# A change to a kernel

A Trainium2 kernel in raw Bass. Each change is traced through the code before it is run; then its result is given, and at the end why.

## The inputs

From the reference program:

~~~python
D_MODEL = 1024
BATCH = 1
SEQ = 256
DEPTH = 2
N_HEADS = 16
HEAD_DIM = D_MODEL // N_HEADS
MOBA_BLOCK = 256
MOBA_TOPK = 3
Q_CHUNK = 32
ROPE_THETA = 10000.0
RWKV_HEAD = 64
RWKV_HEADS = D_MODEL // RWKV_HEAD
DECAY_LORA = 64
AAA_LORA = 64
GATE_LORA = 128
LNX_EPS = 64e-5
D_FF = ((8 * D_MODEL // 3 + 127) // 128) * 128
CONV_WIDTH = 3
N_MIXERS = 2
N_ATTN_LAYERS = (DEPTH + N_MIXERS - 1) // N_MIXERS
N_RWKV_LAYERS = DEPTH // N_MIXERS
RMS_EPS = 1e-6
_first_inputs = first_inputs
_narrow_inputs = first_inputs
CHUNK = 64
Q_BLOCK = 128
MEM_LEN = 256
ROPE_THETA_2 = 500000.0
LN_EPS = 1e-5
DEEPNORM_ALPHA = (2.0 * DEPTH) ** 0.25
DEEPNORM_BETA = (8.0 * DEPTH) ** -0.25
DIFF_HEADS = 8
DIFF_HEAD_DIM = 64
DIFF_ROPE_DIM = DIFF_HEAD_DIM // 4
MLA_HEADS = 8
MLA_Q_RANK = 256
MLA_KV_RANK = 256
MLA_ROPE_DIM = 32
MLA_NOPE_DIM = 96
MLA_V_DIM = 128
IDX_HEADS = 16
IDX_DIM = 64
IDX_ROPE_DIM = IDX_DIM // 4
IDX_TOPK_MAX = 256
MEM_HEADS = 4
N_GROUPS = 4
EXPERTS_PER_GROUP = 4
def setup_inputs(seed=0):
    out = dict(first_inputs(seed))
    for name, value in second_inputs(seed + 1).items():
        if name != "x":
            out[name + "_2"] = value
    return out
def setup_inputs(seed=0):
    import zlib
    import numpy as np
    out = dict(_drawn_inputs(seed))
    spreads = {}
    factors = {'a_lambda_2': 8.0,
     'a_subln_g_2': 8.0,
     'b_q_norm_g_2': 8.0,
     'b_kv_norm_g_2': 8.0,
     'moe_b_group_2': 8.0,
     'moe_b_expert_2': 8.0}
    for name, (base, spread) in spreads.items():
        noise = np.random.default_rng([zlib.crc32(name.encode()), seed]).standard_normal(out[name].shape)
        drawn = base * np.exp(spread * noise) if base else spread * noise
        out[name] = jnp.asarray(drawn.astype(out[name].dtype))
    for name, factor in factors.items():
        out[name] = (out[name] * factor).astype(out[name].dtype)
    return out
~~~

## The kernel

This version passes the check below. Parts that the changes do not touch are left out, as marked.

~~~python
import math
from collections import namedtuple
from contextlib import ExitStack, contextmanager, nullcontext
import numpy as np
import concourse.bass as bass
from concourse import mybir
F32 = mybir.dt.float32
F32R = mybir.dt.float32r
I32 = mybir.dt.int32
ALU = mybir.AluOpType
ACT = mybir.ActivationFunctionType
AX = mybir.AxisListType.X
P = 128
SEQ = 256
D = 1024
T = SEQ // P
KD = D // P
COLS = 512
F_FF = ((8 * D // 3 + 127) // 128) * 128
FT = F_FF // P
# ... lines 21 to 31 left out
HEADS, HD = 16, 64
ALPHA = 4.0 ** 0.25
LN_EPS, RMS_EPS, LNX_EPS = 1e-5, 1e-6, 64e-5
# ... lines 35 to 43 left out
BLK = 2048
# ... lines 45 to 49 left out
    COL[_n] = _at
    _at += _w
# ... lines 52 to 58 stand in the diff
    def up(self, step=1, runs=1):
        self.count += step * runs
        return self.sem
    def at(self, n):
        return self.base + n
def build_program(nc, d, out):
    with ExitStack() as ctx:
        def sb(name, shape, dt=F32):
            return ctx.enter_context(nc.sbuf_tensor(name, shape, dt))
        ring = sb("ring", [P, SLOTS, UNIT])
        h = sb("h", [P, T, D])
        xT = sb("xT", [P, KD, SEQ])
        rows = sb("rows", [P, 2, D])
        ident = sb("ident", [P, P])
# ... lines 73 to 77 left out
        stat = sb("stat", [P, 128])
# ... lines 79 to 84 left out
        def open_part():
            space = ExitStack()
# ... lines 87 to 101 left out
        def bank(b):
            return ps[:, b, :]
        def blk(i):
            return span(i, i + 1)
        def fill(pe, n, b=7, x=None):
            x = ident[:] if x is None else x
            wide = x.rearrange("p (o f) -> p o f", o=1).broadcast_to([P, 2, P])
            for _ in range(n):
                pe.matmul(bank(b)[:, 0:2 * P].rearrange("p (o f) -> p o f", o=2), x, wide, start=True, stop=True, skip_group_check=True)
        def tok(i):
            return blk(i).rearrange("p (t f) -> p t f", t=T)
        def fm(i):
            return blk(i).rearrange("p (k s) -> p k s", k=KD)
        def col(name, i, n=1):
            return cols[:, COL[name] + i:COL[name] + i + n]
        signals = {}
        def sig(name):
            if name not in signals:
                signals[name] = Signal(ctx.enter_context(nc.semaphore(name)))
            return signals[name]
        end, running, open_block = {}, [], ExitStack()
# ... lines 123 to 133 left out
        def until(s, n=None):
            return s.sem, s.count if n is None else s.at(n)
        def link(eng, name, ins, step=1):
            s = sig(name)
            ins.then_inc(s.up(step), step)
            eng.wait_ge(s.sem, s.count)
# ... lines 140 to 174 left out
        def stream(block, n, ahead=None):
            first = pos["issued"]
# ... lines 177 to 189 left out
        def unit_done(j, signal):
            release[j] = signal.sem, signal.count
        def next_unit(n=1):
            pos["unit"] += n
            return pos["unit"] - n
        bn, mv = stat[:, 8:32].rearrange("p (t c s) -> p t c s", t=T, c=2), stat[:, 32:36].rearrange("p (t s) -> p t s", t=T)
# ... lines 196 to 201 stand in the diff
            row_stats(dve, t, c).then_inc(sig("dve_step").up(), 1)
        def scale_rows_by_parts(dve):
            rows_in = sig("rows_loaded")
            for bias in unscaled:
                dve.wait_ge(rows_in.sem, rows_in.base)
                for t in range(T):
                    link(dve, "dve_step", dve.tensor_tensor(h[:, t, :], h[:, t, :], rows[:, 0, :], ALU.mult))
# ... lines 209 to 211 left out
                        link(dve, "dve_step", dve.tensor_tensor(h[:, t, :], h[:, t, :], rows[:, 1, :], ALU.add))
# ... lines 213 to 217 left out
        ms, std, rstd, shift, warm = stat[:, 2:4], stat[:, 4:6], stat[:, 6:8], stat[:, 36:38], stat[:, 38:39]
# ... lines 219 to 221 left out
        def mean_squares(dve, x, first):
            if first:
                for t in range(T):
                    dve.wait_ge(sig(f"x_loaded{t}").sem, 16)
# ... lines 226 to 228 left out
            else:
                dve.wait_ge(*until(sig("dve_step")))
# ... lines 231 to 233 left out
            ms_ready = sig("mean_square")
            if x == "ln":
                dve.tensor_scalar(ms, var, LN_EPS, None, ALU.add).then_inc(ms_ready.up(), 1)
            else:
                link(dve, "dve_step", dve.tensor_tensor(ms, mean, mean, ALU.mult))
# ... lines 239 to 246 stand in the diff
            dve.wait_ge(root.sem, root.at(1))
            if norm.kind == "ln":
                link(dve, "dve_step", dve.reciprocal(rstd, std))
                dve.scalar_tensor_tensor(shift, mean, -1.0, rstd, ALU.mult, ALU.mult).then_inc(inv_ready.up(), 1)
            else:
                dve.reciprocal(rstd, std).then_inc(inv_ready.up(), 1)
                dve.wait_ge(inv_ready.sem, inv_ready.at(1))
            first, second = row_halves()
            for t, c in ((0, first), (0, second), (1, second)):
                if norm.kind == "ln":
                    ins = dve.tensor_scalar(h[:, t, c], h[:, t, c], mean[:, t:t + 1], rstd[:, t:t + 1], ALU.subtract, ALU.mult)
                else:
                    ins = dve.tensor_scalar(norm.src[:, t, c], h[:, t, c], rstd[:, t:t + 1], None, ALU.mult)
# ... lines 260 to 265 stand in the diff
            act.activation(std, ms, ACT.Sqrt).then_inc(root.up(), 1)
            act.wait_ge(inv_ready.sem, inv_ready.at(1))
            for c in row_halves()[:1]:
                if norm.kind == "ln":
                    ins = act.activation(h[:, 1, c], h[:, 1, c], ACT.Identity, bias=shift[:, 1:2], scale=rstd[:, 1:2])
                else:
                    ins = act.activation(norm.src[:, 1, c], h[:, 1, c], ACT.Copy, scale=rstd[:, 1:2])
                ins.then_inc(ready.up(), 1)
        def norm_pe(pe, norm, place, after):
            ready, tp = [sig("normed_dve"), sig("normed_act")], sig("transposed")
            for k in range(KD):
                for t in range(T):
                    if norm.kind != "rows" and k % 4 == 0:
                        done = ready[0] if t == 0 or k else ready[1]
                        pe.wait_ge(done.sem, done.at(1 if k == 0 else 2 + t))
                    if norm.kind == "rows" and t == 0:
                        for x in {0: ("early_rows", "act"), 2: ("rows", "dve")}.get(k, ()):
                            pe.wait_ge(*end[x])
                    ins = pe.transpose(place(k)[:, t * P:(t + 1) * P], norm.src[:, t, k * P:(k + 1) * P], ident[:])
                if k in after:
                    ins.then_inc(tp.up(after[k]), after[k])
# ... lines 287 to 292 stand in the diff
            return k + 1 if k < 4 else KD
        def gain_of(norm, k):
            return norm.gain if norm.gain.shape[-1] == 1 else norm.gain[:, k:k + 1]
        def from_rows(x, scale=None):
            return Norm("rows", scale, None, x, False)
        def norm_x_act(act, norm, xs, k):
            tp, made, high, split = sig("transposed"), sig("x_made"), sig("x_high"), sig("x_split")
            if norm.kind == "ln":
                for m in ((0, 1) if k == 0 else (k + 1,)):
                    if m < KD:
                        act.wait_ge(tp.sem, tp.at(split_turned(m)))
                        act.activation(xT[:, m, :], split_place(m), ACT.Identity, bias=norm.bias[:, m:m + 1], scale=norm.gain[:, m:m + 1]).then_inc(made.up(), 1)
                act.wait_ge(made.sem, made.at(k + 1))
                act.copy(xs[0][:, k, :], xT[:, k, :]).then_inc(high.up(), 1)
                return
            if norm.kind == "turned":
                used = sig("chunk_used")
                if k == 0:
                    act.wait_ge(*end["turned_rows"])
# ... lines 312 to 314 left out
                act.copy(xs[0][:, k, :], turned_place(k)).then_inc(high.up(), 1)
                return
            act.wait_ge(tp.sem, tp.at(split_turned(k)))
            if k >= 6:
                act.wait_ge(split.sem, split.at(k - 1))
            if norm.gain is None:
                act.copy(xs[0][:, k, :], split_place(k)).then_inc(high.up(), 1)
            else:
                act.activation(xs[0][:, k, :], split_place(k), ACT.Copy, scale=gain_of(norm, k)).then_inc(high.up(), 1)
        def norm_x_dve(dve, norm, xs, k):
# ... lines 325 to 328 left out
            elif norm.gain is None:
                ins = dve.tensor_tensor(xs[1][:, k, :], (turned_place if norm.kind == "turned" else split_place)(k), xs[0][:, k, :].bitcast(F32), ALU.subtract)
            else:
                ins = dve.scalar_tensor_tensor(xs[1][:, k, :], split_place(k), gain_of(norm, k), xs[0][:, k, :].bitcast(F32), ALU.mult, ALU.subtract)
            ins.then_inc(split.up(), 1)
# ... lines 334 to 342 stand in the diff
                tp, from_act, from_dve = sig("transposed"), sig("x_from_act"), sig("x_from_dve")
# ... lines 344 to 350 stand in the diff
                        else:
                            act.activation(xT[:, k, :], place(k), ACT.Identity, bias=bias[:, k:k + 1], scale=gain[:, k:k + 1]).then_inc(from_act.up(), 1)
# ... lines 353 to 372 stand in the diff
            with new_block() as block:
                ms_ready, root, inv_ready, rows_in, done = sig("mean_square"), sig("row_root"), sig("inverse_ready"), sig("rows_loaded"), sig("rows_done")
                centred = sig("centred")
                @block.scalar
                def _(act):
                    act.wait_ge(ms_ready.sem, ms_ready.at(1))
                    act.activation(std, ms, ACT.Sqrt).then_inc(root.up(), 1)
                @block.vector
                def _(dve):
                    mean_squares(dve, "ln", False)
                    dve.wait_ge(rows_in.sem, rows_in.base)
                    dve.wait_ge(*end["act"])
                    dve.scalar_tensor_tensor(h[:, 0, :], h[:, 0, :], mean[:, 0:1], rows[:, 0, :], ALU.subtract, ALU.mult).then_inc(centred.up(), 1)
                    dve.wait_ge(root.sem, root.at(1))
                    dve.reciprocal(rstd, std).then_inc(inv_ready.up(), 1)
                    dve.wait_ge(centred.sem, centred.at(1))
                    dve.wait_ge(inv_ready.sem, inv_ready.at(1))
                    dve.scalar_tensor_tensor(h[:, 0, :], h[:, 0, :], rstd[:, 0:1], rows[:, 1, :], ALU.mult, ALU.add).then_inc(done.up(), 1)
                    for f, c in enumerate(row_halves()):
                        dve.scalar_tensor_tensor(h[:, 1, c], h[:, 1, c], mean[:, 1:2], rows[:, 0, c], ALU.subtract, ALU.mult).then_inc(centred.up(), 1)
# ... lines 393 to 402 left out
        def transpose_all(pairs, scale=None, late=False):
            with new_block() as block:
                tp, free = sig("transposed"), [sig("act_evacuated"), sig("dve_evacuated")]
# ... lines 406 to 446 left out
            link(dve, "dve_step", dve.tensor_tensor(b[:, :, half:rot], v[:, :, 0:half], wide(sin[:, half:rot]), ALU.mult))
            return dve.tensor_tensor(v, a, b, ALU.add)
        PART = 1024
        def split_act(act, high, x, ready):
            act.copy(high, x).then_inc(ready.up(), 1)
# ... lines 452 to 458 left out
        def split_operands(bufs, width):
            close_part()
            with ExitStack() as space:
                opened[0] += 1
                yield [[space.enter_context(nc.sbuf_tensor(f"{name}_{x}{opened[0]}", shape, F32R))[:] for x in "hl"]
                       for name, shape in (("x", [P, KD, SEQ]), ("w", [P, bufs, width]))]
            open_part()
# ... lines 466 to 472 stand in the diff
                return ring[:, (j0 + q // KD) % SLOTS, (q % KD) * COLS:(q % KD + 1) * COLS]
            def evacuate(evac, q):
# ... lines 475 to 478 left out
            def _(act):
# ... lines 480 to 492 left out
                if "pe" in end and not carry:
                    act.wait_ge(*end["pe"])
# ... lines 495 to 517 left out
            def _(dve):
                def split_weights(q):
                    dve.wait_ge(high.sem, high.at(q + 1))
                    split_dve(dve, ws[1][:, q % BUFS, :], source(q), ws[0][:, q % BUFS, :]).then_inc(split.up(), 1)
# ... lines 522 to 526 left out
                for q in range(n):
                    if norm is not None and q < KD:
                        norm_x_dve(dve, norm, xs, q)
                    elif q < KD and q % 2 == 0 and not kept:
                        dve.wait_ge(x_high.sem, x_high.at(q // 2 + 1))
                        split_dve(dve, xs[1][:, q:q + 2, :], src[:, q:q + 2, :], xs[0][:, q:q + 2, :]).then_inc(x_split.up(), 1)
                    if norm is None or q:
                        split_weights(q)
                    if q % KD == KD - 1:
                        unit_done(j0 + q // KD, split)
# ... lines 537 to 543 stand in the diff
                return
            if norm.kind == "rows":
# ... lines 546 to 553 stand in the diff
                pe.wait_ge(x_split.sem, x_split.at(q + 1))
            elif q < KD and q % 2 == 0 and not kept:
# ... lines 556 to 562 stand in the diff
                used, evac, tail = sig("chunk_used"), sig("act_evacuated"), sig("rows_finished")
                rows_in = sig("rows_loaded")
                @block.tensor
                def _(pe):
# ... lines 567 to 571 left out
                    for q in range(apart):
                        u, k = q // KD, q % KD
                        chunk_ready(pe, q, norm, kept)
                        if (u >= 2 or carry) and k == 0:
                            pe.wait_ge(evac.sem, evac.at(T * (u - 1) + lead))
# ... lines 577 to 585 left out
                    if residual is not None:
                        for t in range(T):
# ... lines 588 to 591 left out
                            last.then_inc(tail.up(), 1)
                        fill(pe, 4)
                rows_free = end.get("dve")
                def load_rows(sp):
                    if row_src:
                        sp.wait_ge(*rows_free)
                    for i, r in enumerate(row_src):
                        sp.dma_start(rows[:, i, :], r.rearrange("(o f) -> o f", o=1).broadcast_to([P, D])).then_inc(rows_in.up(16), 16)
                def act_evac(act, u):
# ... lines 601 to 606 left out
                def dve_evac(dve, u, t):
                    if residual is not None:
                        if u < units - 1:
# ... lines 610 to 616 stand in the diff
                            dve.wait_ge(sig("rotary_loaded").sem, 32)
# ... lines 618 to 624 stand in the diff
                products = until(used)
                def finish(act):
                    act.wait_ge(*products)
                    for t in range(T):
                        act.copy(dest(units - 1, t), bank(T * ((units - 1) % 2) + t)).then_inc(evac.up(), 1)
# ... lines 630 to 635 stand in the diff
                    pe.wait_ge(free.sem, free.at(n + m // 2 - 3))
                for k in range(KD):
                    last = pe.matmul(bank((n + 3 + m // 2) % 4)[:, (m % 2) * SEQ:(m % 2 + 1) * SEQ], w[:, k, m * P:(m + 1) * P],
                                     src[:, k, :], start=(k == 0), stop=(k == KD - 1))
# ... lines 640 to 642 left out
        def project_features(src, dst, units=2, act_aside=None, dve_aside=None, norm=None, operands=None, later=False):
            j0 = next_unit(units)
            with nullcontext(operands) if operands else split_operands(BUFS, COLS) as (xs, ws), new_block() as block:
# ... lines 646 to 658 left out
                def act_evac(act, u):
# ... lines 660 to 685 left out
            def finish(act):
                act.wait_ge(*products)
                for n in range(2):
                    o = dst[:, 4 * (units - 1) + 2 * n:4 * (units - 1) + 2 * n + 2, :]
                    act.copy(o, bank(2 * ((units - 1) % 2) + n).rearrange("p (m s) -> p m s", m=2)).then_inc(evac.up(), 1)
            return finish
        def attention(maps, q, k, v, dv, o, scale, masked, work, diff=False, halves=False):
# ... lines 693 to 702 left out
            with new_block() as block:
# ... lines 704 to 740 left out
                def _(dve):
# ... lines 742 to 744 left out
                    for i in range(maps + MIX):
                        if i < maps:
# ... lines 747 to 750 left out
                            for t in range(T):
                                c = slice(at[t], at[t] + width[t])
                                if masked:
                                    dve.tensor_tensor_reduce(s_sb[:, b, c], bank(s_bank[i % ns])[:, c], mask[:, t, 0:width[t]], -scale, -MASKED, ALU.add, ALU.min,
                                                             accum_out=nmax[:, b, t:t + 1]).then_inc(s_out.up(), 1)
# ... lines 756 to 767 left out
                                link(dve, "dve_step", dve.tensor_scalar(rs[:, b, :], rs[:, b, :], nlam[:], None, ALU.mult))
# ... lines 769 to 850 left out
        def tables_dve(dve):
            def step(ins):
                link(dve, "dve_step", ins)
# ... lines 854 to 894 left out
            for t in range(T):
                for n, (c, s, half) in enumerate([(cosd, sind, DIFF_ROPE // 2), (cosr, sinr, MLA_ROPE // 2)]):
# ... lines 897 to 899 left out
                    dve.tensor_copy(c[:, t, half:2 * half], cs)
                    dve.tensor_scalar(s[:, t, 0:half], sn, -1.0, None, ALU.mult)
# ... lines 902 to 915 stand in the diff
                for u in range(n_units + 1):
                    order += [(u, c) for c in range(4) if u < n_units] + [(u - 1, c) for c in (4, 5) if u]
                number = {x: q for q, x in enumerate(order)}
# ... lines 919 to 927 left out
                with new_block() as block:
                    x_ready, high, split, used = (sig(x) for x in ("x_split", "weights_high", "weights_split", "chunk_used"))
                    biased, conv_ready, act_ready, hid_made, hid_high, hid_ready = (sig(x) for x in ("gate_biased", "conv_ready", "gate_active", "hidden_made", "hidden_high", "hidden_ready"))
                    rows_in, ahead_in, summed = sig("rows_loaded"), sig("ahead_loaded"), sig("rows_finished")
                    def wait_used(eng, u, c):
# ... lines 933 to 941 stand in the diff
                        for u, c in order:
                            pe.wait_ge(split.sem, split.at(number[u, c] + 1))
                            w = [chunk(part, u, c) for part in range(2)]
# ... lines 945 to 960 left out
                        pe.wait_ge(hid_ready.sem, hid_ready.at(n_units))
                        for t in range(T):
                            for n in range(2):
                                for c in (4, 5):
                                    mm = quarter(n_units - 1, c, t, n)
                                mm.then_inc(summed.up(), 1)
                        fill(pe, 4, 0)
                    @block.scalar
                    def _(act):
                        def split_chunk(u, c):
                            q = number[u, c]
                            if c == 0:
                                act.wait_ge(loaded[(j0 + u) % SLOTS].sem, 16 * ((j0 + u) // SLOTS + 1))
# ... lines 974 to 982 stand in the diff
                            act.dma_start(rows[:, n, :], r.rearrange("(o f) -> o f", o=1).broadcast_to([P, D])).then_inc(rows_in.up(16), 16)
                        for u in range(n_units + 1):
                            b = u % 2
                            if u < n_units:
# ... lines 987 to 996 left out
                                for f in range(2):
                                    ft = 2 * u + f
                                    act.activation(conv[:, b, f, :], g[:, f, :], ACT.Identity, bias=col("conv_b", layer * FT + ft),
                                                   scale=col("conv_w", (layer * 3 + 2) * FT + ft)).then_inc(biased.up(), 1)
# ... lines 1001 to 1009 left out
                        if ahead:
                            act.wait_ge(ahead_in.sem, ahead_in.count)
                        load_root(act)
                    @block.vector
                    def _(dve):
# ... lines 1015 to 1022 stand in the diff
                            b = u % 2
                            if u < n_units:
                                for c in range(4):
                                    if (u, c) not in EARLY:
                                        split_chunk(u, c)
# ... lines 1028 to 1042 left out
                            if u < n_units:
                                wait_used(dve, u, 3)
                                dve.wait_ge(act_ready.sem, act_ready.at(u + 1))
# ... lines 1046 to 1057 stand in the diff
            open_part()
        def first_attention():
            project(6, norm=split_norm("rms", col("norm_mix", 0, KD), z=tok(0), first=True), dest=lambda u, t: tok(u // 2)[:, t, (u % 2) * COLS:(u % 2 + 1) * COLS],
                    rotary=lambda u: (8, HD, 0, HD, cos0, sin0, blk(3)) if u < 4 else None)
# ... lines 1062 to 1068 left out
        def rwkv():
            BKs = span(3, 5).rearrange("p (m c w s) -> p m c w s", m=KD, c=NCH, w=2)
            UV = span(6, 8).rearrange("p (c g m v) -> p c g m v", c=NCH, g=2, m=KD)
            gT = fm(9)
# ... lines 1073 to 1080 stand in the diff
            g2, hidden = tails[1][:, 0:1024], tails[1][:, 1024:1792]
            hw, ha, hg = hidden[0:64, 0:256], hidden[0:64, 256:512], hidden[:, 512:768]
            def features(x):
# ... lines 1084 to 1094 left out
            root = mask.rearrange("p t s -> p (t s)")[0:HEADS, 0:SEQ]
# ... lines 1096 to 1103 left out
            W_HID, A_HID, G_HID, W_OUT, A_OUT, G_OUT, K_OUT, R_OUT, V_OUT, LAST = 0, 1, 2, 3, 7, 11, 15, 19, 23, 27
            with new_block() as block:
                mix_ready, mm, evac = [sig(f"mix_ready_{x}") for x in "wagkrv"], sig("product_ready"), sig("act_evacuated")
                c_in, g2_in = sig("small_loaded"), sig("gate_lora_loaded")
                kk_raw, kx_ready, sq, ss_mm, nrm, inv_ready, wide_mm, wide_used = (sig(x) for x in (
                    "kk_ready", "keys_scaled", "squares_ready", "scores_ready", "row_root", "inverse_ready", "spread_ready", "spread_used"))
                rk_ready, bonus_mm, cum_ready, diff_ready = sig("bonus_terms"), sig("transposed"), sig("cumsum_ready"), sig("cumsum_before")
                exp_ready, exp_used = sig("exps_ready"), sig("exps_used")
                @block.vector
# ... lines 1113 to 1126 stand in the diff
                    dve.wait_ge(evac.sem, evac.at(W_OUT + 4))
                    for m in range(KD):
# ... lines 1129 to 1135 left out
                    dve.tensor_tensor(sgm, cum, sgm, ALU.subtract).then_inc(diff_ready.up(), 1)
                    dve.wait_ge(evac.sem, evac.at(K_OUT + 4))
                    for m in range(KD):
                        dve.tensor_scalar(kk[:, m, :], kx[:, m, :], col("k_k", m), None, ALU.mult).then_inc(kk_raw.up(), 1)
# ... lines 1140 to 1143 left out
                    dve.reciprocal(rin, root).then_inc(inv_ready.up(), 1)
# ... lines 1145 to 1172 left out
                    dve.tensor_copy(bonus[:].rearrange("p c m -> p (c m)"), bank(4)[:, 0:NCH * KD]).then_inc(sig("dve_step").up(), 1)
# ... lines 1174 to 1186 left out
                    def up(n, wo, hid):
                        for f in range(4):
                            pe.wait_ge(evac.sem, evac.at(n + f - 3))
                            for m in range(2):
                                c = (2 * f + m) * P
                                last = pe.matmul(bank((n + 3 + f) % 4)[:, m * SEQ:(m + 1) * SEQ], wo[:, c:c + P], hid, start=True, stop=True)
                            last.then_inc(mm.up(), 1)
# ... lines 1194 to 1244 left out
                def _(act):
# ... lines 1246 to 1250 left out
                    def product(n):
# ... lines 1252 to 1255 left out
                    for n, dst, bias in ((W_OUT, sgm, "w0"), (A_OUT, ax, "a0")):
                        for f in range(4):
                            src = product(n + f)
# ... lines 1259 to 1264 left out
                    def copy_values(u):
                        for t in range(T):
                            src = product(V_OUT + 2 * u + t)
# ... lines 1268 to 1309 left out
            VY, NT_BANK, X_BANK, M_BANK, STEP_BANK = 0, 2, 4, 6, 7
# ... lines 1311 to 1336 left out
            with new_block() as block:
# ... lines 1338 to 1534 left out
                        act.wait_ge(sig("mean_square").sem, sig("mean_square").at(c + 1))
# ... lines 1536 to 1539 left out
                def _(dve):
                    def step(ins):
                        link(dve, "dve_step", ins)
# ... lines 1543 to 1593 left out
                    for c in range(NCH):
# ... lines 1595 to 1611 left out
                        dve.tensor_tensor(by_pair(Y), by_pair(Y), by_head(sm), ALU.subtract).then_inc(sig("centred").up(), 1)
# ... lines 1613 to 1619 left out
                        dve.tensor_scalar(stat[:, 16:24], sm, 1.0 / HD, LNX_EPS, ALU.mult, ALU.add).then_inc(sig("mean_square").up(), 1)
# ... lines 1621 to 1627 left out
                        dve.wait_ge(sig("row_root").sem, sig("row_root").at(c + 1))
                        step(dve.reciprocal(stat[:, 48:56], stat[:, 32:40]))
                        step(dve.tensor_tensor(by_pair(Y), by_pair(Y), by_head(stat[:, 48:56]), ALU.mult))
# ... lines 1631 to 1640 stand in the diff
                def _(sp):
                    wait(sp, "u_ready", NCH)
# ... lines 1643 to 1648 stand in the diff
        def final_norm_act(act, q):
            if q == 1:
                ms_ready, root = sig("mean_square"), sig("row_root")
                act.wait_ge(ms_ready.sem, ms_ready.at(1))
                act.activation(std, ms, ACT.Sqrt).then_inc(root.up(), 1)
        def final_norm_dve(dve, q):
            if q == 0:
                mean_squares(dve, "rms", False)
            if q == 2:
                root, rows_in = sig("row_root"), sig("rows_loaded")
                dve.wait_ge(root.sem, root.at(1))
# ... lines 1660 to 1671 left out
        def differential():
# ... lines 1673 to 1679 left out
            with new_block() as block:
                sq, ms, root = sig("squares_ready"), sig("mean_square"), sig("row_root")
# ... lines 1682 to 1699 left out
                    link(dve, "dve_step", dve.tensor_scalar(stat[:, 48:49], col("subln", 0), 1.0 - LAMBDA_INIT, None, ALU.mult))
# ... lines 1701 to 1705 left out
                        dve.tensor_tensor(x, x, r.broadcast_to([P, T, 4, P]), ALU.mult).then_inc(sig("dve_step").up(), 1)
# ... lines 1707 to 1716 left out
        def mixture(layer, gain, shift, store=None):
            row_src = (d["ln_g"][3 * layer + 2], d["ln_b"][3 * layer + 2])
# ... lines 1719 to 1722 left out
            space = ExitStack()
# ... lines 1724 to 1728 left out
            wide = space.enter_context(nc.sbuf_tensor(f"expert_inputs{layer}", [P, 2 * BLK], F32))[:]
# ... lines 1730 to 1738 left out
            bias, rank = w[:, 192:212], w[:, 212:216]
            sel, place = w[:, 224:256].rearrange("p (t g e) -> p t g e", t=T, g=4), w[:, 256:288]
# ... lines 1741 to 1743 left out
            hids = w[:, 1024:1152].rearrange("p (f s) -> p f s", f=2)
            put_w = blk(2)
            xs = [wide[:, b * BLK:(b + 1) * BLK].rearrange("p (k s) -> p k s", k=KD) for b in range(2)]
# ... lines 1747 to 1766 left out
            with new_block() as block:
                got, mm, e_in, e_out = sig("small_loaded"), sig("product_ready"), sig("max_ready"), sig("exps_ready")
                chosen, placed, known, high = sig("experts_chosen"), sig("tokens_placed"), sig("overflow_known"), sig("tokens_high")
                low, from_act, from_dve = sig("tokens_low"), sig("x_from_act"), sig("x_from_dve")
                gu, dn, summed, scaled, rows_in = sig("gate_up_done"), sig("down_done"), sig("experts_summed"), sig("rows_scaled"), sig("rows_loaded")
# ... lines 1772 to 1791 left out
                def at(i, u):
                    return i * EPG + u
# ... lines 1794 to 2055 left out
                    def step(ins):
                        link(dve, "dve_step", ins)
# ... lines 2058 to 2239 left out
                    def step(ins):
                        link(dve, "dve_step", ins)
# ... lines 2242 to 2310 left out
                        dve.tensor_scalar(mask[:, t, 0:hi - lo], left[:, lo:hi], TAKEN / 2, MASKED, ALU.is_gt, ALU.mult).then_inc(sig("dve_step").up(), 1)
# ... lines 2312 to 2503 left out
    before, upto = (s_ < t_).astype(f), (s_ <= t_).astype(f)
# ... lines 2505 to 2552 left out
~~~

## The check

Each version is built for the chip and then run in the instruction-level simulator with its race detector on. The run must end, and the outputs must be finite and agree with the reference within bounds. A version can fail by a data race, a semaphore race, a deadlock, NaN or inf, wrong values, a read of memory that it has not written, or a refusal by the build. The simulator fills memory that was never written with NaN and refuses most reads of bytes that still belong to an earlier tile. The race detector takes semaphore waits and drains, with what follows from them, as order. Queue order serves between TensorE's matmuls and transposes, except in the row-tile case below; on another engine it does not order a compute instruction's write after an earlier compute instruction's read, whatever the distance. It also counts as data races, when nothing orders them, two engines on one PSUM bank and 32-partition quadrant, reads included; two matmuls from different row tiles of one tiling mode into one bank and quadrant; and two Pool instructions in which different Q7 cores both read or both write the same 16 partitions, the cores being counted from each operand's start partition. A wait on an engine's compute instruction covers its earlier compute instructions. Most reads of SBUF or PSUM bytes last written under another tensor's name are refused, padding included.

## Change 1, to the kernel above

~~~diff
--- before.py
+++ after.py
@@ -52,7 +52,7 @@
 N_COLS = _at
 COL["ln_g"], COL["ln_b"] = 0, 6 * KD
 LN_COLS = 2 * 6 * KD
-Norm = namedtuple("Norm", "kind gain bias src first")
+Norm = namedtuple("Norm", "kind gain bias src first finish added busy", defaults=(None, None, ()))
 class Signal:
     def __init__(self, sem):
         self.sem, self.base, self.count = sem, 0, 0
@@ -196,6 +196,12 @@
         unscaled = []
         def row_stats(dve, t, c):
             return dve.bn_stats(bn[:, t, c, :], h[:, t, c * 512:(c + 1) * 512])
+        def add_rows_only(dve, t, c, product):
+            x = h[:, t, c * 512:(c + 1) * 512]
+            dve.tensor_tensor(x, x, product, ALU.add).then_inc(sig("rows_done").up(), 1)
+        def rows_left(order, busy, finish):
+            s = sig("rows_done")
+            end.update(finish=finish, busy=busy, added={x: (s.sem, s.count + n) for x, n in order.items()})
         def add_residual(dve, t, c, scale, product):
             x = h[:, t, c * 512:(c + 1) * 512]
             link(dve, "dve_step", dve.scalar_tensor_tensor(x, x, scale, product, ALU.mult, ALU.add))
@@ -239,8 +245,50 @@
                 dve.scalar_tensor_tensor(ms, ms, RMS_EPS, var, ALU.add, ALU.add).then_inc(ms_ready.up(), 1)
         def row_halves():
             return [slice(f * 512, (f + 1) * 512) for f in range(2)]
+        ss = stat[:, 8:12].rearrange("p (t c) -> p t c", t=T)
+        scaled_ident = blk(0)[:, 0:T * P].rearrange("p (t s) -> p t s", t=T)
+        def rms_act(act, norm, between=None):
+            sq, ms_ready, root = sig("row_stats"), sig("mean_square"), sig("row_root")
+            for t in range(T):
+                for c, f in enumerate(row_halves()):
+                    if not norm.first:
+                        act.wait_ge(*norm.added[t, c])
+                    elif c == 0:
+                        act.wait_ge(sig(f"x_loaded{t}").sem, 16)
+                    act.activation(blk(1)[:, (2 * t + c) * 512:(2 * t + c + 1) * 512], h[:, t, f], ACT.Square, accum_out=ss[:, t, c:c + 1]).then_inc(sq.up(), 1)
+                    if between is not None and t == 0 and c == 0:
+                        between()
+                act.wait_ge(ms_ready.sem, ms_ready.at(t + 1))
+                act.wait_ge(sq.sem, sq.at(2 * t + 2))
+                act.activation(std[:, t:t + 1], ss[:, t, 1:2], ACT.Sqrt, bias=ms[:, t:t + 1], scale=1.0 / D).then_inc(root.up(), 1)
+        def rms_dve(dve, norm, between=None):
+            sq, ms_ready, root, ready = sig("row_stats"), sig("mean_square"), sig("row_root"), sig("normed_dve")
+            for t in range(T):
+                if norm.finish is not None:
+                    norm.finish(dve, t)
+                dve.wait_ge(sq.sem, sq.at(2 * t + 1))
+                dve.tensor_scalar(ms[:, t:t + 1], ss[:, t, 0:1], 1.0 / D, RMS_EPS, ALU.mult, ALU.add).then_inc(ms_ready.up(), 1)
+                if between is not None and t == 0:
+                    between()
+                dve.wait_ge(root.sem, root.at(t + 1))
+                link(dve, "dve_step", dve.reciprocal(rstd[:, t:t + 1], std[:, t:t + 1]))
+                dve.tensor_scalar(scaled_ident[:, t, :], ident[:], rstd[:, t:t + 1], None, ALU.mult).then_inc(ready.up(), 1)
+        def rms_pe(pe, norm, place, bank_of, after):
+            ready, tp = sig("normed_dve"), sig("transposed")
+            late = [k for k in range(KD) if bank_of(k) in norm.busy]
+            for t in range(T):
+                pe.wait_ge(ready.sem, ready.at(t + 1))
+                for n, k in enumerate([k for k in range(KD) if k not in late] + late if t == 0 else range(KD)):
+                    if t == 0 and late and k == late[0]:
+                        pe.wait_ge(*norm.added[1, 1])
+                    ins = pe.matmul(place(k)[:, t * P:(t + 1) * P], h[:, t, k * P:(k + 1) * P], scaled_ident[:, t, :], start=True, stop=True, skip_group_check=True)
+                    if t and k in after:
+                        ins.then_inc(tp.up(after[k]), after[k])
         def norm_dve(dve, norm):
             if norm.kind in ("rows", "turned"):
+                return
+            if norm.kind == "rms":
+                rms_dve(dve, norm)
                 return
             root, inv_ready, ready = sig("row_root"), sig("inverse_ready"), sig("normed_dve")
             mean_squares(dve, norm.kind, norm.first)
@@ -260,6 +308,9 @@
                 ins.then_inc(ready.up(), 1)
         def norm_act(act, norm):
             if norm.kind in ("rows", "turned"):
+                return
+            if norm.kind == "rms":
+                rms_act(act, norm)
                 return
             ms_ready, root, inv_ready, ready = sig("mean_square"), sig("row_root"), sig("inverse_ready"), sig("normed_act")
             act.wait_ge(ms_ready.sem, ms_ready.at(1))
@@ -287,6 +338,8 @@
         def split_place(k):
             return bank(2 + k)[:, 0:SEQ] if k < 6 else bank(k)[:, SEQ:2 * SEQ]
         SPLIT_AFTER = {0: 1, 1: 1, 2: 1, 3: 1, 7: 4}
+        def split_bank(k):
+            return 2 + k if k < 6 else k
         def turned_place(k):
             return bank(4 + k % 4)[:, k // 4 * SEQ:(k // 4 + 1) * SEQ]
         def split_turned(k):
@@ -334,9 +387,12 @@
         def split_norm(kind, gain, bias=None, z=None, first=False):
             if kind == "ln":
                 unscaled.append(bias is not None)
-            return Norm(kind, gain, bias, z if kind == "rms" else h, first)
+            if first or kind == "ln":
+                return Norm(kind, gain, bias, h, first)
+            return Norm(kind, gain, None, h, False, end["finish"], end["added"], end["busy"])
         def norm(kind, gain, bias=None, z=None, fills=(3, 4)):
-            norm = Norm(kind, gain, bias, z if kind == "rms" else h, False)
+            norm = split_norm(kind, gain, bias)
+            unscaled.clear()
             def place(k):
                 return bank(k // 2)[:, (k % 2) * SEQ:(k % 2 + 1) * SEQ]
             with new_block() as block:
@@ -344,7 +400,7 @@
                 @block.scalar
                 def _(act):
                     norm_act(act, norm)
-                    for k in (0, 1, 4, 5):
+                    for k in range(KD) if bias is None else (0, 1, 4, 5):
                         act.wait_ge(tp.sem, tp.at((k | 1) + 1))
                         if bias is None:
                             act.activation(xT[:, k, :], place(k), ACT.Copy, scale=gain[:, k:k + 1]).then_inc(from_act.up(), 1)
@@ -353,20 +409,19 @@
                 @block.vector
                 def _(dve):
                     norm_dve(dve, norm)
-                    for k in (2, 3, 6, 7):
+                    for k in () if bias is None else (2, 3, 6, 7):
                         dve.wait_ge(tp.sem, tp.at((k | 1) + 1))
-                        if bias is None:
-                            ins = dve.tensor_scalar(xT[:, k, :], place(k), gain[:, k:k + 1], None, ALU.mult)
-                        else:
-                            ins = dve.tensor_scalar(xT[:, k, :], place(k), gain[:, k:k + 1], bias[:, k:k + 1], ALU.mult, ALU.add)
-                        ins.then_inc(from_dve.up(), 1)
+                        dve.tensor_scalar(xT[:, k, :], place(k), gain[:, k:k + 1], bias[:, k:k + 1], ALU.mult, ALU.add).then_inc(from_dve.up(), 1)
                 @block.tensor
                 def _(pe):
                     fill(pe, fills[0], end["bank"])
-                    norm_pe(pe, norm, place, {1: 2, 3: 2, 5: 2, 7: 2})
+                    if kind == "rms":
+                        rms_pe(pe, norm, place, lambda k: k // 2, {1: 2, 3: 2, 5: 2, 7: 2})
+                    else:
+                        norm_pe(pe, norm, place, {1: 2, 3: 2, 5: 2, 7: 2})
                     fill(pe, fills[1])
             end.update(act=until(from_act), dve=until(from_dve))
-            end["features"] = [until((from_act, from_dve)[k // 2 % 2], k // 4 * 2 + k % 2 + 1) for k in range(KD)]
+            end["features"] = [until(from_act, k + 1) if bias is None else until((from_act, from_dve)[k // 2 % 2], k // 4 * 2 + k % 2 + 1) for k in range(KD)]
             if kind != "rms":
                 unscaled.append(bias is not None)
         def norm_out(store):
@@ -466,7 +521,7 @@
         BUFS, FIRST_FILL = 4, 9
         TURN_AT = 12
         EVAC_AT = BUFS - 1
-        def split_projection(block, j0, units, src, xs, ws, act_evac, dve_evac, act_first=None, act_between=None, dve_between=None, norm=None, kept=False, carry=None, later=False):
+        def split_projection(block, j0, units, src, xs, ws, act_evac, dve_evac, act_first=None, act_between=None, dve_between=None, norm=None, kept=False, carry=None, later=False, rows_later=False):
             x_high, x_split, high, split, used = (sig(x) for x in ("x_high", "x_split", "weights_high", "weights_split", "chunk_used"))
             n = KD * units
             def source(q):
@@ -537,7 +592,7 @@
                     if dve_between is not None:
                         dve_between(dve, q)
                     evacuate(lambda u, k: dve_evac(dve, u, k // 2) if k in (0, 2) else None, q)
-                for t in range(T):
+                for t in () if rows_later else range(T):
                     dve_evac(dve, units - 1, t)
         def open_rows(pe, norm):
             if norm is None or norm.kind == "turned":
@@ -546,8 +601,11 @@
                 norm_pe(pe, norm, split_place, SPLIT_AFTER)
             else:
                 fill(pe, FIRST_FILL if norm.first else 3, end["bank"])
-                norm_pe(pe, norm, split_place, SPLIT_AFTER)
-                fill(pe, 1 if norm.first else 2, 0)
+                if norm.kind == "rms":
+                    rms_pe(pe, norm, split_place, split_bank, SPLIT_AFTER)
+                else:
+                    norm_pe(pe, norm, split_place, SPLIT_AFTER)
+                fill(pe, 0 if norm.first else 2, 0)
         def chunk_ready(pe, q, norm, kept=False):
             x_split, split = sig("x_split"), sig("weights_split")
             if norm is not None and q < KD:
@@ -556,7 +614,7 @@
                 pe.wait_ge(x_split.sem, x_split.at(q // 2 + 1))
             pe.wait_ge(split.sem, split.at(q + 1))
         def project(units, dest=None, src=None, rotary=None, residual=None, row_src=(), loads_due=None, norm=None, act_aside=None, dve_aside=None, operands=None, kept=False, carry=None, later=False, turn=None):
-            lead = T if carry else 0
+            lead, plain = T if carry else 0, residual == 1.0
             src = xT if src is None else src
             j0 = next_unit(units)
             with nullcontext(operands) if operands else split_operands(BUFS, COLS) as (xs, ws), new_block() as block:
@@ -610,7 +668,10 @@
                             dve.wait_ge(used.sem, used.at(KD * (u + 1)))
                         else:
                             dve.wait_ge(tail.sem, tail.at(t + 1))
-                        add_residual(dve, t, u, residual, bank(T * (u % 2) + t))
+                        if plain:
+                            add_rows_only(dve, t, u, bank(T * (u % 2) + t))
+                        else:
+                            add_residual(dve, t, u, residual, bank(T * (u % 2) + t))
                     elif rotary is not None and rotary(u) is not None:
                         heads, dh, at, rot, cos, sin, tmp = rotary(u)
                         if j0 == 0 and u == 0:
@@ -618,7 +679,7 @@
                         dve.wait_ge(evac.sem, evac.at(lead + T * u + t + 1))
                         link(dve, "dve_step", rope(dve, dest(u, t), heads, dh, at, rot, cos[:, t, :], sin[:, t, :], tmp))
                         end["turned"] = until(sig("dve_step"))
-                split_projection(block, j0, units, src, xs, ws, act_evac, dve_evac, act_between=act_aside, dve_between=dve_aside, norm=norm, kept=kept, carry=carry, later=later)
+                split_projection(block, j0, units, src, xs, ws, act_evac, dve_evac, act_between=act_aside, dve_between=dve_aside, norm=norm, kept=kept, carry=carry, later=later, rows_later=plain)
                 stream(block, units if loads_due is None else loads_due, first_loads if j0 == 0 else load_rows)
             if residual is None:
                 end.update(pe=until(used), act=until(evac), dve=until(sig("weights_split")))
@@ -630,6 +691,12 @@
                 return finish
             else:
                 end.update(pe=until(tail), dve=until(sig("dve_step")), bank=7)
+                if plain:
+                    ends = [until(tail, t + 1) for t in range(T)]
+                    def finish_rows(dve, t):
+                        dve.wait_ge(*ends[t])
+                        add_rows_only(dve, t, units - 1, bank(T * ((units - 1) % 2) + t))
+                    rows_left({(0, 0): -1, (1, 0): 0, (0, 1): 1, (1, 1): 2}, (T * ((units - 1) % 2) + 1,), finish_rows)
         def project_fm(pe, w, src, n, out_bank, free):
             for m in range(4):
                 if m % 2 == 0 and n + m // 2 >= 4:
@@ -902,14 +969,16 @@
                     dve.tensor_copy(s[:, t, half:2 * half], sn)
                     yield
         def ffn_stage(n_units, layer, norm, row_src=(), ahead=()):
-            j0 = next_unit(n_units)
+            j0, last = next_unit(n_units), bool(row_src)
             close_part()
             close_part()
             bufs = 4
             with ExitStack() as space:
                 def parts_of(name, shape):
                     return [space.enter_context(nc.sbuf_tensor(f"{name}_{x}{layer}", shape, F32R))[:] for x in "hl"]
-                xs, ws, hids = parts_of("ffn_x", [P, KD, SEQ]), parts_of("ffn_w", [P, bufs, PART]), parts_of("ffn_hid", [P, 2, 2, SEQ])
+                xs = parts_of("ffn_x", [P, KD, SEQ])
+                both = space.enter_context(nc.sbuf_tensor(f"ffn_w{layer}", [P, bufs, 2, PART], F32R))
+                ws, hids = [both[:, :, part, :] for part in range(2)], parts_of("ffn_hid", [P, 2, 2, SEQ])
                 act_out = blk(0)[:, 0:1024].rearrange("p (b f s) -> p b f s", b=2, f=2)
                 conv = blk(0)[:, 1024:2048].rearrange("p (b f s) -> p b f s", b=2, f=2)
                 order = []
@@ -933,9 +1002,7 @@
                         eng.wait_ge(used.sem, used.at(number[u, c] + 1))
                     @block.tensor
                     def _(pe):
-                        fill(pe, 3, end["bank"])
-                        norm_pe(pe, norm, split_place, SPLIT_AFTER)
-                        fill(pe, 4, 0)
+                        rms_pe(pe, norm, split_place, split_bank, SPLIT_AFTER)
                         def quarter(u, c, t, n):
                             return three(pe, bank(4 + 2 * t + n), [x[:, u % 2, c - 4, t * P:(t + 1) * P] for x in hids], [chunk(part, u, c)[:, n * 512:(n + 1) * 512] for part in range(2)],
                                          u == 0 and c == 4, u == n_units - 1 and c == 5)
@@ -974,9 +1041,7 @@
                             if q >= bufs:
                                 act.wait_ge(used.sem, used.at(q - bufs + 1))
                             split_act(act, chunk(0, u, c), source(u, c), high)
-                        act.wait_ge(*end["pe"])
-                        split_chunk(0, 0)
-                        norm_act(act, norm)
+                        rms_act(act, norm, lambda: split_chunk(0, 0))
                         for k in range(KD):
                             norm_x_act(act, norm, xs, k)
                         for n, r in enumerate(row_src):
@@ -1015,8 +1080,7 @@
                         def split_chunk(u, c):
                             dve.wait_ge(high.sem, high.at(number[u, c] + 1))
                             split_dve(dve, chunk(1, u, c), source(u, c), chunk(0, u, c)).then_inc(split.up(), 1)
-                        norm_dve(dve, norm)
-                        split_chunk(0, 0)
+                        rms_dve(dve, norm, lambda: split_chunk(0, 0))
                         for k in range(KD):
                             norm_x_dve(dve, norm, xs, k)
                         for u in range(n_units + 1):
@@ -1046,12 +1110,19 @@
                                 dve.tensor_tensor(act_out[:, b], act_out[:, b], up, ALU.mult).then_inc(hid_made.up(), 1)
                                 dve.wait_ge(hid_high.sem, hid_high.at(u + 1))
                                 split_dve(dve, hids[1][:, b], act_out[:, b], hids[0][:, b]).then_inc(hid_ready.up(), 1)
-                        for t in range(T):
+                        for t in range(T) if last else ():
                             for c in range(2):
                                 dve.wait_ge(summed.sem, summed.at(2 * t + c + 1))
                                 add_residual(dve, t, c, 1.0, bank(4 + 2 * t + c))
                     stream(block, n_units)
                 end.update(pe=until(summed), dve=until(sig("dve_step")), bank=0)
+                if not last:
+                    ends = {(t, c): until(summed, 2 * t + c + 1) for t in range(T) for c in range(2)}
+                    def finish_rows(dve, t):
+                        for c in range(2):
+                            dve.wait_ge(*ends[t, c])
+                            add_rows_only(dve, t, c, bank(4 + 2 * t + c))
+                    rows_left({(t, c): 2 * t + c + 1 for t in range(T) for c in range(2)}, (6, 7), finish_rows)
                 if ahead:
                     end.update(rows=until(ahead_in), early_rows=until(ahead_in), act=until(sig("hidden_high")))
             open_part()
@@ -1073,8 +1144,8 @@
             sgm, xx = fm(4), fm(0)
             kx, ax, rx = fm(8), fm(2), fm(5)
             pc = stat[:, 64:96].rearrange("p (m c) -> p m c", m=KD)
-            norm("rms", col("norm_mix", KD, KD), z=tok(0))
-            j0 = next_unit(7)
+            norm("rms", col("norm_mix", KD, KD), fills=(0, 3))
+            j0, features_in = next_unit(7), end["features"]
             tails = [ring[:, (j0 + i) % SLOTS, 2 * BLK:3 * BLK] for i in range(SLOTS)]
             spare = tails[2]
             ARs = [tails[i].rearrange("p (m c w s) -> p m c w s", m=KD, c=NCH // 2, w=2) for i in (3, 0)]
@@ -1113,14 +1184,15 @@
                 def _(dve):
                     def step(ins):
                         link(dve, "dve_step", ins)
-                    for x in ("act", "dve"):
-                        dve.wait_ge(*end[x])
-                    link(dve, "dve_step", dve.tensor_tensor(xx[:, :, 1:SEQ], xT[:, :, 0:SEQ - 1], xT[:, :, 1:SEQ], ALU.subtract))
-                    link(dve, "dve_step", dve.tensor_scalar(xx[:, :, 0:1], xT[:, :, 0:1], -1.0, None, ALU.mult))
                     for n, x in enumerate("wagkrv"):
                         if x == "v":
                             dve.wait_ge(mm.sem, mm.at(A_HID + 1))
                         for k in range(KD):
+                            if n == 0 and k in (0, 2, 4):
+                                g = slice(k, KD if k == 4 else k + 2)
+                                dve.wait_ge(*features_in[g.stop - 1])
+                                dve.tensor_tensor(xx[:, g, 1:SEQ], xT[:, g, 0:SEQ - 1], xT[:, g, 1:SEQ], ALU.subtract)
+                                step(dve.tensor_scalar(xx[:, g, 0:1], xT[:, g, 0:1], -1.0, None, ALU.mult))
                             dve.scalar_tensor_tensor(mixes[x][:, k, :], xx[:, k, :], col("mu", mu_of[x] * KD + k), xT[:, k, :], ALU.mult, ALU.add).then_inc(mix_ready[n].up(), 1)
                     dve.wait_ge(mix_ready[5].sem, mix_ready[5].at(KD))
                     dve.wait_ge(c_in.sem, c_in.at(64))
@@ -1631,10 +1703,6 @@
                         step(dve.tensor_tensor(Y, Y, lnx[0], ALU.mult))
                         dve.tensor_tensor(Z, Y, W2, ALU.add).then_inc(n["z_ready"].up(), 1)
                     gate(NCH - 1)
-                    for t in range(T):
-                        for u in range(2):
-                            dve.wait_ge(out_done.sem, out_done.at(T * t + u + 1))
-                            add_residual(dve, t, u, 1.0, bank(OUT_BANK + 2 * t + u))
                 first = pos["issued"]
                 pos["issued"] = first + 3
                 @block.sync
@@ -1643,6 +1711,12 @@
                     for j in range(first, first + 3):
                         load(sp, j)
             end.update(pe=until(out_done), dve=until(sig("dve_step")), bank=6)
+            ends = {(t, u): until(out_done, T * t + u + 1) for t in range(T) for u in range(2)}
+            def finish_rows(dve, t):
+                for u in range(2):
+                    dve.wait_ge(*ends[t, u])
+                    add_rows_only(dve, t, u, bank(OUT_BANK + 2 * t + u))
+            rows_left({(t, u): 2 * t + u + 1 for t in range(T) for u in range(2)}, (OUT_BANK + 2, OUT_BANK + 3), finish_rows)
         memK, memV = fm(0), tok(1)
         def ln_cols(i):
             return col("ln_g", i * KD, KD), col("ln_b", i * KD, KD)
~~~

### Trace

1. Hunks in order.
- `Norm` gains `finish added busy`.
- `add_rows_only` and `rows_left`: adds into `h` counted on `rows_done`, with absolute targets stored in `end`.
- `ss` (stat 8:12), `scaled_ident` (blk(0) columns 0:256), `rms_act`, `rms_dve`, `rms_pe`; early returns in `norm_dve` and `norm_act`.
- `split_bank`.
- `split_norm` takes finish, added and busy from `end`; `norm` calls it and then clears `unscaled`; for rms ACT makes all eight `xT` slices, and `end["features"]` becomes `until(from_act, k + 1)`.
- `split_projection` gets `rows_later`; `open_rows` uses `rms_pe`; `project` gets `plain` and `finish_rows`.
- `ffn_stage`: weights interleaved as `both` [P, 4, 2, 1024]; fills and the `end["pe"]` wait removed; final adds postponed unless `last`.
- `rwkv`: per-group waits on `features_in` replace the waits on `end["act"]` and `end["dve"]`; final adds postponed.

2. Are the `rows_done` targets right? In `project` with two units, unit 0 gives two adds inside the block, so `s.count - 1` and `s.count` name (0,0) and (1,0). The later `finish_rows` gives (0,1) as count+1 and (1,1) as count+2. The mapping `{(0, 0): -1, (1, 0): 0, (0, 1): 1, (1, 1): 2}` agrees. In `ffn_stage` and `rwkv` all four adds come later in order t, c, giving 1, 2, 3, 4 = `2 * t + c + 1`. These agree too.

3. Can ACT and DVE deadlock in the rms chain? For t=0, DVE runs `finish(0)`, then waits `sq.at(1)`. ACT's first square waits `added[0, 0]`, which `finish(0)` or the earlier block supplies. DVE makes `ms`, signals 1; ACT squares (0,1), waits ms 1 and sq 2, and signals root 1. DVE then makes rstd and `scaled_ident[:, 0]` and signals ready 1. For t=1 the values are sq 3, ms 2, sq 4, root 2, ready 2. PE's extra wait on `norm.added[1, 1]` is met by `finish(1)`, which does not need PE's transposes. The chain ends.

4. Is the statistic right? `ms` holds ss0/1024 + eps; Sqrt takes ss1 * (1/1024) + `ms`, then the reciprocal. That is the rms over 1024 columns. The bias and the accumulator are [P, 1] columns of `stat`; the square outputs are four disjoint 512-column pieces of blk(1). PE computes h.T times a diagonal of rstd, so each token's column carries its own factor.

5. Do PE's reads of `h` follow the adds? Ready t+1 follows root t+1, which follows both squares of row t, each of which waited for its add. Ordered for both rows.

6. PSUM against the pending adds: for project, busy is bank T*(1)+1 = 3. Bank 2 is read by `finish(0)` before ready 1. Bank 3 holds k=1 in `split_bank`; it is moved late behind `added[1, 1]`. For the ffn, banks 4 and 5 are read by `finish(0)`, and 6 and 7 are declared busy. With `norm`'s place in banks 0 to 3 nothing meets them; its closing `fill(pe, fills[1])` uses bank 7, after ready 2, which follows the (1,1) add. No conflict stands here.

7. `ffn_stage` drops `act.wait_ge(*end["pe"])` before `split_chunk(0, 0)`. Without it nothing here makes ACT wait for the last unit 1 products of the preceding projection, which may still read its split operands. Chunk 0 lies 16 to 24 KiB above the ffn base (two 8 KiB `ffn_x` tensors first). Whether that meets the old `w_` tensors depends on what two `close_part()` calls free, which is left out. This stays undecided and carries no weight.

8. `rwkv` next. `norm("rms", ..., fills=(0, 3))` runs `rms_pe` with `after = {1: 2, 3: 2, 5: 2, 7: 2}`. PE does t=0, k=0..7, then t=1, k=0..7; in the t=1 pass `transposed` rises to 2 after k=1, 4 after k=3, 6 after k=5, 8 after k=7. Every t=1 matmul reads `scaled_ident[:, 1, :]`, which is blk(0) columns 128:256.

9. ACT for k=0 and 1 waits `tp.at((k | 1) + 1)` = 2, writes `xT[:, 0]` and `xT[:, 1]`, and brings `from_act` to 2. At that value PE is known to have finished only t=1, k=0 and 1.

10. The DVE loop in the next block: at n=0, k=0, g = slice(0, 2), it waits `features_in[1]`, which is `from_act` 2. It then writes `xx[:, 0:2, 1:SEQ]`. Where is `xx`? `xx = fm(0)`, and `fm(i)` is `blk(i).rearrange("p (k s) -> p k s", k=KD)`, so `xx[:, 0, :]` is blk(0) columns 0:256: exactly `scaled_ident`.

11. Is there an order between that write and PE's reads at t=1, k=2..7? DVE's last knowledge of PE comes through `from_act` 2, hence `transposed` 2. The six remaining matmuls read columns 128:256 later, and their completions are seen only at `from_act` 3, 5 and 7. Before, the removed loop `for x in ("act", "dve"): dve.wait_ge(*end[x])` waited for all of the norm's evacuations. No printed line takes its place: the DVE body opens with `step` and goes straight into the loop. The block opener is left out, but the old code needed those explicit waits at this same boundary, so blocks do not appear to join the engines. The Trainium skill's overview page says engines run in parallel and meet only through semaphores.

12. Would another access hide it? `scaled_ident[:, 0, :]` is safe, since its readers come before the t=1 pass. Group 2:4 writes columns 512:1024, clear of the diagonal. Only the first group overlaps, but both engines touch the same columns on every partition, and DVE writes them.

13. The rest of that loop: `tensor_tensor` has no increment, but `step` on the following `tensor_scalar` waits for a later DVE instruction and so covers it. The `xT` slices are covered by the group waits. The `unscaled.clear()` in `norm` cannot be judged for ln without the unseen callers; for rms nothing printed is pending.

14. Weighing: steps 7 and 13 leave open points on unseen lines. Steps 8 to 11 give an unordered pair in printed code: a DVE write of `xx[:, 0, :]` against PE reads of `scaled_ident[:, 1, :]` for k=2..7. The missing order holds on every schedule, and the race detector should report it before the values are compared. The forecast is a data race in SBUF at the start of the `rwkv` mix.

Verdict before the run: it fails with a data race (chance of passing: 6 in 100).

### Result

The version failed with a data race.

~~~text
RaceCondition: Single-core race (core 0)
WRITE(arena0_0) without proper synchronization with prior op READ(arena0_0) which is PE instruction #1950, but this WRITE is only synchronized with PE instructions through #1944.
Prior Instruction I-3729 :  PE Matmult out=[dt.float32@ps_set+1920:[[4096, 128], [1, 128]]] in=[dt.float32@arena0_0_set+128:[[6144, 128], [1, 128]], dt.float32@h_set+1920:[[2048, 128], [1, 128]]] start_tensor_calc=True stop_tensor_calc=True tile_size=(128, 128) tile_position=(0, 0)  update:S[transposed]+=2
Current Instruction I-3736 : DVE TensorTensor wait:S[x_from_act]>=2 out=[dt.float32@arena0_0_set+1:[[6144, 128], [256, 2], [1, 255]]] in=[dt.float32@xT_set:[[2048, 128], [256, 2], [1, 255]], dt.float32@xT_set+1:[[2048, 128], [256, 2], [1, 255]]] op=AluOpType.subtract 
~~~

## Trying a fix

Step 11 found this: the WRITE is `xx[:, 0:2, 1:SEQ]`, which waits for `x_from_act` 2; the READ is the k=7 matmul (`h_set+1920`) on `scaled_ident[:, 1, :]` (`arena0_0_set+128`). The first group needs the norm's final `transposed` count.

~~~diff
--- before.py
+++ after.py
@@ -1146,5 +1146,5 @@
             pc = stat[:, 64:96].rearrange("p (m c) -> p m c", m=KD)
             norm("rms", col("norm_mix", KD, KD), fills=(0, 3))
-            j0, features_in = next_unit(7), end["features"]
+            j0, features_in, scales_read = next_unit(7), end["features"], until(sig("transposed"))
             tails = [ring[:, (j0 + i) % SLOTS, 2 * BLK:3 * BLK] for i in range(SLOTS)]
             spare = tails[2]
@@ -1191,4 +1191,6 @@
                             if n == 0 and k in (0, 2, 4):
                                 g = slice(k, KD if k == 4 else k + 2)
+                                if k == 0:
+                                    dve.wait_ge(*scales_read)
                                 dve.wait_ge(*features_in[g.stop - 1])
                                 dve.tensor_tensor(xx[:, g, 1:SEQ], xT[:, g, 0:SEQ - 1], xT[:, g, 1:SEQ], ALU.subtract)
~~~

The captured count is reached by the k=7 matmul of the second row pass, so every read of `scaled_ident` precedes the first write of `xx`. The group waits on ACT stay. Later increments of `transposed` come from PE after the counted ones, so they should not race. The main risk is a hidden second fault: the postponed adds of `rwkv` and the following `ffn_stage`, with left-out buffers, have not yet run. Chance of passing: 60 in 100.

The patched version failed with a data race.

~~~text
PsumBankConflict: PSUM bank conflict (core 0): PE WRITE(ps) and the earlier Activation READ(ps) both use PSUM bank 3, partitions 0-31, and nothing orders them: the earlier instruction is Activation instruction #293 and engine PE is only synchronized with Activation instructions through #287. Two engines may not access one 2048-byte PSUM bank within the same 32-partition quadrant at the same time, reads included and whether or not their bytes overlap (here partitions 0-127 on Activation and 0-63 on PE): the bank is one single-ported RAM per partition and the hardware does not arbitrate. On trn2 the NEFF runs to completion and NRT reports TRAINIUM_NC_ERROR_TYPE_PSUM_COLLISION (NRT_EXEC_COMPLETED_WITH_ERR, code 1004), a colliding read can return corrupted data and a colliding Activation or DVE write is mostly dropped; measured for every pairing of a PE write, an Activation read or write and a DVE read or write in one block, clean across quadrants and across banks. Order the two with a semaphore wait, or put them on different banks. (neuron-cc's scheduler fences such pairs, in a pass con
~~~

### A second try, on top of the first

The first fault is gone; another one that it hid now shows. The message, cut after "in a pass con", sets Activation #293 reading bank 3 against a PE write to partitions 0-63, with PE knowing ACT through #287. In `norm`, bank 3 holds k=6 and 7, and #287 to #293 fits the second to the eighth `xT` copy. The change's `features_in` waits let DVE signal `mix_ready` after `from_act` 2; the 64-row product (likely `W_HID` in bank 3) thus may start while ACT still reads k=7. The removed `end["act"]` wait covered PE through DVE. PE itself needs `from_act` at `KD`. The end of `norm` is chosen because `rwkv`'s first product line is left out; the wait there covers banks 0 to 3.

~~~diff
--- before.py
+++ after.py
@@ -421,4 +421,6 @@
                         norm_pe(pe, norm, place, {1: 2, 3: 2, 5: 2, 7: 2})
                     fill(pe, fills[1])
+                    if kind == "rms":
+                        pe.wait_ge(from_act.sem, from_act.at(KD))
             end.update(act=until(from_act), dve=until(from_dve))
             end["features"] = [until(from_act, k + 1) if bias is None else until((from_act, from_dve)[k // 2 % 2], k // 4 * 2 + k % 2 + 1) for k in range(KD)]
~~~

ACT raises `from_act` eight times in the rms case, needing only PE's earlier transposes, so the wait ends and every later PE write follows the reads of banks 0 to 3. DVE keeps its per-group waits. The ln case, with four ACT copies, is untouched. What weighs against a pass is a further hidden fault: the postponed adds of `rwkv` and the early weight split of the next `ffn_stage`, over left-out buffers. Chance of passing: 62 in 100.

The patched version passed the check.

The pass confirms that the two waits together close both reported races; the first hunk alone failed, the second was not run without the first, and the patched version was not run on a chip. Both add real order, so the patch cures the faults. It gives up the first `xx` group beginning before the transposes end, and PE beginning the `rwkv` products before ACT's last copy. `W_HID` in bank 3 was a guess at left-out lines. A wait directly before the first `rwkv` product would be another place.

## Why change 1 failed

Two rules decide the case. By the check, only semaphore waits and drains, with what follows from them, order two engines. The Trainium skill's overview calls unsynchronised access to one memory a real hazard.

The second fault has its own rule: two engines may not use one PSUM bank and 32-partition quadrant unless they are ordered, reads included. The check states it, and the Trainium skill's PSUM page gives it per bank and quadrant, whether or not the bytes overlap.

Before the change, the loop `for x in ("act", "dve"): dve.wait_ge(*end[x])` protected both places. It held DVE until every evacuation of the norm, so no mix, and no product waiting for one, could begin earlier. The waits on `features_in` kept the order for the `xT` slices alone, and left out the diagonal that PE still read and the banks that ACT still read.

For the SBUF pair, a chip could get a wrong `xT`; no run shows whether its timing there would do so.

The trace in hindsight. Steps 8 to 11 decided the first fault: the alias of `xx` with `scaled_ident`, and `from_act` 2 covering PE's matmuls only through t = 1, k = 1. The message confirms the pair.

Step 6 examined the banks of `norm` only against the pending adds. It did not ask who still reads banks 0 to 3 when the next block begins. Step 9 held what that question needed, and the second run answered it.

Step 7's doubt about the dropped `act.wait_ge(*end["pe"])` rests on the left-out `close_part`. The patched version leaves that removal alone and passes, which settles it for the check only. Steps 2 and 6 assume two units from unseen callers, which the literal offsets -1, 0, 1, 2 support. Step 13's `unscaled.clear()` drew no complaint in the patched version.

To carry over. When a change replaces a wait on a whole stage by waits on its parts, list every buffer the remaining parts still read or write, scratch and PSUM banks included. Then take each access that may now come early, those of engines it releases included. Where it meets a remaining access of another engine on the same bytes, with a write among the two, or in the same PSUM bank and quadrant, reads included, check that some wait still orders the two.
